# A change to a kernel

A Trainium2 kernel in Tile for eight cores. Each change is traced through the code before it is run; then its result is given, and at the end why.

## The inputs

From the reference program:

~~~python
D_MODEL = 1024
BATCH = 1
SEQ = 1024
DEPTH = 2
N_MIXERS = 2
HEAD_DIM = 64
ROPE_THETA = 500000.0
ROT_DIM = HEAD_DIM // 4
DIL_GROUPS = ((128, 1), (512, 4), (2048, 16))
DIL_HEADS = 4
N_DIL_HEADS = len(DIL_GROUPS) * DIL_HEADS
DIL_WIDTH = N_DIL_HEADS * HEAD_DIM
WIN_BLOCK = 64
MEM_LEN = 256
MEM_HEADS = 4
MEM_WIDTH = MEM_HEADS * HEAD_DIM
MLA_HEADS = 8
MLA_NOPE = 64
MLA_ROPE = 32
MLA_V = 64
Q_LORA = 256
KV_LORA = 128
MLA_Q_BLOCK = 128
N_GROUPS = 4
EXPERTS_PER_GROUP = 8
N_EXPERTS = N_GROUPS * EXPERTS_PER_GROUP
TOP_K = 2
D_EXPERT = 512
MOE_BLOCK = 128
LN_EPS = 1e-5
RMS_EPS = 1e-6
NEG_INF = -1e30
ALPHA = (2 * DEPTH) ** 0.25
BETA = (8 * DEPTH) ** -0.25
N_A_LAYERS = (DEPTH + 1) // 2
N_B_LAYERS = DEPTH // 2
A_IN_WIDTH = 3 * DIL_WIDTH + MEM_WIDTH
B_IN_WIDTH = Q_LORA + KV_LORA + MLA_ROPE + MEM_WIDTH
A_OUT_IN = DIL_HEADS * HEAD_DIM + MEM_WIDTH
B_OUT_IN = MLA_HEADS * MLA_V + MEM_WIDTH
kernel_name = "hybrid_dilated_mla_hmoe_encoder"
def setup_float32(seed: int = 0) -> dict:
    key = jax.random.key(0)
    ks = iter(jax.random.split(key, 32))
    def nrm(shape, scale):
        return jax.random.normal(next(ks), shape, jnp.float32) * scale
    D = D_MODEL
    return {
        "x": nrm((BATCH, SEQ, D), 1.0),
        "mem": nrm((BATCH, MEM_LEN, D), 1.0),
        "a_w_in": nrm((N_A_LAYERS, D, A_IN_WIDTH), D ** -0.5),
        "a_w_out": nrm((N_A_LAYERS, A_OUT_IN, D), A_OUT_IN ** -0.5 * BETA),
        "b_w_in": nrm((N_B_LAYERS, D, B_IN_WIDTH), D ** -0.5),
        "b_q_norm": 1.0 + nrm((N_B_LAYERS, Q_LORA), 0.02),
        "b_w_qb": nrm((N_B_LAYERS, Q_LORA, MLA_HEADS * (MLA_NOPE + MLA_ROPE)), Q_LORA ** -0.5),
        "b_kv_norm": 1.0 + nrm((N_B_LAYERS, KV_LORA), 0.02),
        "b_w_kvb": nrm((N_B_LAYERS, KV_LORA, MLA_HEADS * (MLA_NOPE + MLA_V)), KV_LORA ** -0.5),
        "b_w_out": nrm((N_B_LAYERS, B_OUT_IN, D), B_OUT_IN ** -0.5 * BETA),
        "mem_w_kv": nrm((DEPTH, D, 2 * MEM_WIDTH), D ** -0.5),
        "ln_mix_g": 1.0 + nrm((DEPTH, D), 0.02),
        "ln_mix_b": nrm((DEPTH, D), 0.02),
        "ln_ffn_g": 1.0 + nrm((DEPTH, D), 0.02),
        "ln_ffn_b": nrm((DEPTH, D), 0.02),
        "router_w_grp": nrm((DEPTH, D, N_GROUPS), D ** -0.5),
        "router_b_grp": nrm((DEPTH, N_GROUPS), 0.01),
        "router_w_exp": nrm((DEPTH, D, N_EXPERTS), D ** -0.5),
        "router_b_exp": nrm((DEPTH, N_EXPERTS), 0.01),
        "exp_w_gate": nrm((DEPTH, N_EXPERTS, D, D_EXPERT), D ** -0.5),
        "exp_w_up": nrm((DEPTH, N_EXPERTS, D, D_EXPERT), D ** -0.5),
        "exp_w_down": nrm((DEPTH, N_EXPERTS, D_EXPERT, D), D_EXPERT ** -0.5 * BETA),
    }
def setup_float32(seed=0):
    import zlib
    import numpy as np
    out = dict(_drawn_inputs(seed))
    spreads = {}
    factors = {'b_q_norm': 8.0, 'b_kv_norm': 8.0, 'router_b_grp': 7.754, 'router_b_exp': 7.27}
    for name, (base, spread) in spreads.items():
        noise = np.random.default_rng([zlib.crc32(name.encode()), seed]).standard_normal(out[name].shape)
        drawn = base * np.exp(spread * noise) if base else spread * noise
        out[name] = __import__('jax').numpy.asarray(drawn.astype(out[name].dtype))
    for name, factor in factors.items():
        out[name] = (out[name] * factor).astype(out[name].dtype)
    return out
def setup_inputs():
    return {k: jnp.asarray(v).astype(jnp.bfloat16) for k, v in setup_float32(0).items()}
~~~

## The kernel

This version passes the check below. Parts that the changes do not touch are left out, as marked.

~~~python
import math
from contextlib import ExitStack
import numpy as np
import concourse.bass as bass
from concourse import mybir
from concourse.replica_groups import get_cc_xor_peer_info
BF = mybir.dt.bfloat16
HF = mybir.dt.float16
F32 = mybir.dt.float32
U32 = mybir.dt.uint32
I32 = mybir.dt.int32
AF = mybir.ActivationFunctionType
ALU = mybir.AluOpType
AX = mybir.AxisListType
NEG = -1e30
ALPHA = 4.0 ** 0.25
C = 16
POS = 256
PARTS = ((0, 1), (1, 3))
G8 = [list(range(8))]
DBG = False
def input_shard_spec():
    return {}
def _consts():
# ... lines 25 to 61 left out
    c["iotac"] = POS + np.tile(np.arange(1, C + 1, dtype=np.float32), (128, 32))
    return c
def kernel(tc, ins, outs):
    with ExitStack() as es:
        _body(tc, ins, outs[0], es)
def _body(tc, ins, out, es):
# ... lines 68 to 73 left out
    def dump(name, ap):
        if DBG:
            d = nc.dram_tensor("dbg_" + name, list(ap.shape), ap.dtype, kind="ExternalOutput")
            nc.sync.dma_start(out=d[:], in_=ap)
# ... lines 78 to 81 left out
    def pa(shape, dt=F32, name="pa"):
        return ps.tile(shape, dt, tag="a", name=name)
    def pb(shape, dt=F32, name="pb"):
        return ps.tile(shape, dt, tag="b", name=name)
    def pbig(shape, dt=F32, name="pbig"):
        return ps.tile(shape, dt, tag="big", name=name)
    def P1(shape, dt=BF, name=None):
        return per.tile(shape, dt, name=name)
    flip = [0]
    def evac(out_, in_):
        flip[0] ^= 1
        if flip[0]:
            return nc.vector.tensor_copy(out=out_, in_=in_)
        return nc.scalar.activation(out=out_, in_=in_, func=AF.Copy)
    last = [None]
    def mm(o, l, r, start, stop, sk=False):
        last[0] = nc.tensor.matmul(o, lhsT=l, rhs=r, start=start, stop=stop, skip_group_check=sk)
    def after(ins_, other, sync=False):
        kind = mybir.DependencyClass.Sync if sync else mybir.DependencyClass.NoSync
        tc.add_manual_dep(ins_.ins, other.ins.name, mybir.DependencyInfo(kind, mybir.DependencyReason.DATA), reason="load order")
    def warm(n, dep=None):
        p = pa([128, 512], F32, "warm")
        for i in range(n):
            prev = last[0]
            mm(p[:], ones[:, 0:128], ones[:], True, True)
            if prev is not None:
                after(last[0], prev)
            if dep is not None:
                after(last[0], dep, True)
                dep = None
    chain = []
    def paced(out_, in_, small=False):
        d = nc.sync.dma_start(out=out_, in_=in_)
        if len(chain) > 1 and not small:
            after(d, chain[-2], True)
        if chain:
            after(d, chain[-1])
        chain.append(d)
        return d
    phA = ExitStack()
    pA = phA.enter_context(tc.sbuf_pool(name="pA", bufs=1))
# ... lines 123 to 128 left out
    wA = pS.tile([128, 8, 2560], BF, name="wA")
    wa = ins["a_w_in"][0].rearrange("(k p) f -> p k f", p=128)
    def ldw(eng, c0, c1, ka=0, kb=8):
        d = eng.dma_start(out=wA[:, ka:kb, c0:c1], in_=wa[:, ka:kb, c0:c1])
        if eng is nc.sync:
            after(d, xod)
# ... lines 135 to 139 left out
    xo = wk.tile([128, 1024], BF, tag="xres", name="xo")
# ... lines 141 to 144 left out
    warm(16)
    identh = P1([128, 128], HF, name="identh")
    nc.vector.tensor_copy(out=identh[:], in_=ident[:])
    rot = P1([128, 128], name="rot")
    after(nc.sync.dma_start(out=rot[:], in_=cst["rot"][:]), xod)
    ropa = pS.tile([128, 2, 128], HF, name="ropa")
# ... lines 151 to 159 left out
    memin = pA.tile([128, 2, 1024], BF, name="memin")
    after(nc.sync.dma_start(out=memin[:], in_=ins["mem"][0].rearrange("(a p) d -> p a d", p=128)), xod)
    wm0 = pA.tile([128, 8, 2, 64], BF, name="wm0")
    wm = ins["mem_w_kv"][0].rearrange("(k p) f -> p k f", p=128)
    nc.sync.dma_start(out=wm0[:, :, 0, :], in_=wm[:, :, bass.ds(h * 64, 64)])
    nc.sync.dma_start(out=wm0[:, :, 1, :], in_=wm[:, :, bass.ds(h * 64 + 256, 64)])
    masks = pA.tile([128, 4, 256], BF, name="masks")
    nc.sync.dma_start(out=masks[:], in_=cst["masks"][bass.ds(u, 1)].rearrange("o p (m f) -> p (o m) f", m=4))
# ... lines 168 to 173 left out
    wm1 = [pA.tile([128, 4, 512], BF, name="wm1_%d" % i) for i in range(2)]
    def load_more(dep):
        prev = dep
        def ld(o, i):
            nonlocal prev
            d = nc.sync.dma_start(out=o, in_=i)
            after(d, prev, prev is dep)
            prev = d
        for i in range(2):
            ld(wm1[i][:], ins["mem_w_kv"][1].rearrange("(k p) f -> p k f", p=128)[:, 4 * i:4 * i + 4, :])
        ld(awo[0:64], ins["a_w_out"][0, 0:256, :].rearrange("(h p) d -> p h d", p=64))
        ld(awo[64:128], ins["a_w_out"][0, 256:512, :].rearrange("(h p) d -> p h d", p=64))
# ... lines 186 to 189 left out
        nc.gpsimd.tensor_copy(out=iotau[:], in_=iota32[:])
        chain.append(prev)
    lnp = {}
    wr = {}
    br = {}
    def load_layer(l, ld=lambda o, i: nc.sync.dma_start(out=o, in_=i)):
        for nm in ("ln_mix_g", "ln_mix_b", "ln_ffn_g", "ln_ffn_b"):
            t = wk.tile([128, 1024], BF, tag=nm, name=nm, bufs=1)
            ld(t[:], ins[nm][l:l + 1, :].broadcast_to([128, 1024]))
            lnp[nm, l] = t
        t = wk.tile([128, 8, 40], BF, tag="wr", name="wr")
# ... lines 201 to 204 left out
        t = wk.tile([1, 40], BF, tag="br", name="br")
# ... lines 206 to 211 left out
    def load_experts(l, es_, dep=None, which=(0, 1, 2)):
        for e in es_:
            pool = wx if e < 3 else pX[0]
            if (l, e) not in wE:
                wE[l, e] = (pool.tile([128, 8, 512], BF, tag="wg", name="wg"), pool.tile([128, 8, 512], BF, tag="wu", name="wu"), pool.tile([128, 4, 1024], BF, tag="wd", name="wd"))
            for i in which:
                t = wE[l, e][i]
                n = t.shape[1] // 2
                src = ins[("exp_w_gate", "exp_w_up", "exp_w_down")[i]][l, bass.ds(pid * 4 + e, 1)].rearrange("o (k p) f -> p (o k) f", p=128)
                for i in range(2):
                    d = paced(t[:, n * i:n * i + n], src[:, n * i:n * i + n])
                    if dep is not None:
                        after(d, dep, True)
                        dep = None
    def xpose8(src, dst, dt=BF):
        p = pa([128, 8, 128], dt, "tp")
        for k in range(8):
            nc.tensor.transpose(p[:, k, :], src[:, 128 * k:128 * k + 128], (ident if dt == BF else identh)[:])
        evac(dst[:, 0:4], p[:, 0:4])
        evac(dst[:, 4:8], p[:, 4:8])
    def exchange(outs_, parts, pat, repeat=False):
        with tc.collective(replica_groups=G8, shared_outs=outs_, sems=len(outs_)) as cc:
            incs = []
            for sem, o, part in zip(cc.sems, outs_, parts):
                kw = {"repeat": pat} if repeat else {"rearrange": pat}
                incs.append(cc.remote_dma_broadcast_einops(o, part(), remote_sem=sem, **kw))
            for sem, o, inc in zip(cc.sems, outs_, incs):
                cc.wait_inc(sem, inc, acquire=[o])
    def a2a(o, i, pat, repeat=False):
        exchange([o], [lambda: i], pat, repeat)
    A2A = "R p S f -> S p R f"
    xaT = pS.tile([128, 8, 128], BF, name="xaT")
    xpose8(xo[:], xaT[:])
    skv = pS.tile([128, 4, 2, 2, 128], HF, name="skv")
    sq = pS.tile([128, 4, 2, 2, 64], HF, name="sq")
    sv = pS.tile([128, 4, 2, 128], HF, name="sv")
    qz = pA.tile([128, 4, 512], HF, name="qz")
    nc.gpsimd.memset(qz[:], 0.0)
    def proj(c0, c1):
        p = pb([128, 4, 128], F32, "proj")
        for hh in range(4):
            for k in range(8):
                for i, c in enumerate((c0, c1)):
                    mm(p[64 * i:64 * i + 64, hh, :], wA[:, k, c + 64 * hh:c + 64 * hh + 64], xaT[:, k, :], k == 0, k == 7, True)
        return p
    def halves(ap):
        return ap.rearrange("p h (w i) -> p h w i", w=2)
    def rope_raw(p, dst, rows):
        raw = pS.tile([128, 4, 128], HF, tag="ropr", name="ropr", bufs=3)
        nc.scalar.activation(out=raw[0:rows], in_=p[0:rows], func=AF.Copy)
        if rows < 128:
            nc.scalar.activation(out=dst[rows:128], in_=halves(p[rows:128]), func=AF.Copy)
        return raw
    def rope(raw, dst, rows):
        r = pa([128, 4, 128], F32, "rot")
        mm(r[0:rows], rot[0:rows, 0:rows], raw[0:rows], True, True)
        t = pS.tile([128, 4, 128], HF, tag="ropt", name="ropt", bufs=2)
        nc.vector.tensor_tensor(out=t[0:rows], in0=r[0:rows], in1=ropa[0:rows, 1, :].unsqueeze(1).to_broadcast([rows, 4, 128]), op=ALU.mult)
        nc.vector.tensor_tensor(out=raw[0:rows], in0=raw[0:rows], in1=ropa[0:rows, 0, :].unsqueeze(1).to_broadcast([rows, 4, 128]), op=ALU.mult)
        nc.vector.tensor_tensor(out=dst[0:rows], in0=halves(raw[0:rows]), in1=halves(t[0:rows]), op=ALU.add)
    rk = pA.tile([128, 8, 2, 128], HF, name="rk")
    rq = pA.tile([128, 8, 2, 64], HF, name="rq")
    rv = pA.tile([128, 8, 128], HF, name="rv")
# ... lines 275 to 277 left out
    def make_k():
        raws["k0"] = rope_raw(proj(768, 1024)[:], kdst[0], 128)
        raws["k1"] = rope_raw(proj(1280, 2048)[:], kdst[1], 64)
        rope(raws["k0"], kdst[0], 128)
        raws["q0"] = rope_raw(proj(0, 256)[:], qdst[0], 128)
        rope(raws["k1"], kdst[1], 64)
        for t in range(2):
            for w in range(2):
                nc.vector.tensor_copy(out=skv[:, :, 1, t, 64 * w:64 * w + 64], in_=kdst[t][:, :, 1 - w, :])
        return skv[:].rearrange("p h u t f -> p (h u) (t f)")
    def make_q():
        raws["q1"] = rope_raw(proj(512, 2304)[:], qdst[1], 64)
        rope(raws["q0"], qdst[0], 128)
        rope(raws["q1"], qdst[1], 64)
        return sq[:].rearrange("p h w t f -> p (h w) (t f)")
    vready = [None]
    def make_v():
        p = proj(1536, 1792)
        nc.scalar.activation(out=sv[:, :, 0, :], in_=p[:], func=AF.Copy)
        for w in range(2):
            vready[0] = nc.vector.tensor_copy(out=sv[:, :, 1, 64 * w:64 * w + 64], in_=p[:, :, 64 - 64 * w:128 - 64 * w])
        return sv[:].rearrange("p h u f -> p (h u) f")
    exchange([rk[:].rearrange("p r t f -> p r (t f)"), rq[:].rearrange("p r t f -> p r (t f)"), rv[:]], [make_k, make_q, make_v], A2A)
    phS.close()
    pV = phA.enter_context(tc.sbuf_pool(name="pV", bufs=1))
    awo = pV.tile([128, 4, 1024], BF, name="awo")
    load_more(vready[0])
    load_experts(0, [0, 1])
    load_experts(0, [2], None, (0,))
    vm = pA.tile([128, 2, 128], HF, name="vm")
    nc.gpsimd.memset(vm[:, :, 0:64], 1.0)
    kmT = pA.tile([128, 256], HF, name="kmT")
    nc.gpsimd.memset(kmT[0:64, :], 0.0)
    memT = pA.tile([128, 8, 256], BF, name="memT")
    for a in range(2):
        xpose8(memin[:, a, :], memT[:, :, 128 * a:128 * a + 128])
    p = pb([128, 256], F32, "pkm")
    for k in range(8):
        mm(p[64:128, :], wm0[:, k, 0, :], memT[:, k, :], k == 0, k == 7)
    evac(kmT[64:128, :], p[64:128, :])
    p = pb([128, 2, 64], F32, "pvm")
    for a in range(2):
        for k in range(8):
            mm(p[:, a, :], memT[:, k, 128 * a:128 * a + 128], wm0[:, k, 1, :], k == 0, k == 7)
    evac(vm[:, :, 64:128], p[:])
    kT = pA.tile([128, 2, 1088], HF, name="kT")
    for t in range(2):
        evac(kT[:, t, 64:1088].rearrange("p (w r i) -> p r w i", w=2, r=8), rk[:, :, t, :].rearrange("p r (w i) -> p r w i", w=2))
    nc.vector.tensor_copy(out=kT[:, 0, 0:64], in_=kT[:, 0, 1024:1088])
    for g in range(4):
        b = 64 * (g % 2)
        evac(qz[b:b + 64, g, :].rearrange("p (r i) -> p r i", r=8), rq[b:b + 64, :, g // 2, :])
    nm = pV.tile([128, 4, 4], BF, name="nm")
    q0 = qz[:, 0, :]
    qm = qz[:, 3, :]
    k0 = kT[:, 0, :]
    def mk(j):
        return masks[:, 0 if j == 0 else (2 if j == 3 else 1), :]
    k1v = kT[:, 0, 64:1088].rearrange("p (i r) -> p r i", r=4)
    q1v = qz[:, 1, :].rearrange("p (i r) -> p r i", r=4)
    k2v = kT[:, 1, 64:1088].rearrange("p (i r) -> p r i", r=16)
    q2v = qz[:, 2, :].rearrange("p (i r) -> p r i", r=16)
    s = pbig([128, 4, 256], F32, "s0")
    for j in range(4):
# ... lines 342 to 345 left out
    for r in range(4):
        mm(s[:, r, :], q1v[:, r, :], k1v[:, r, :], True, False)
        mm(s[:, r, :], ident[:], masks[:, 3, :], False, True)
    nc.vector.tensor_reduce(out=nm[:, 1, :], in_=s[:], axis=AX.X, op=ALU.max, negate=True)
    s2 = pb([128, 4, 64], F32, "s2")
    for b in range(4):
        for c in range(4):
            mm(s2[32 * c:32 * c + 32, b, :], q2v[:, 4 * b + c, :], k2v[:, 4 * b + c, :], True, True)
    nc.vector.tensor_reduce(out=nm[:, 2, :], in_=s2[:], axis=AX.X, op=ALU.max, negate=True)
    nMz = pV.tile([128, 512], BF, name="nMz")
    nc.gpsimd.memset(nMz[:], 0.0)
    ones0 = pV.tile([128, 128], BF, name="ones0")
    nc.gpsimd.memset(ones0[:], 0.0)
    nc.gpsimd.memset(ones0[0:1], 1.0)
    zero = pV.tile([128, 128], BF, name="zero")
    nc.gpsimd.memset(zero[:], 0.0)
    rowt = pV.tile([1, 512], F32, name="rowt")
    r0 = pa([1, 512], F32, "r0")
    for j in range(4):
        mm(r0[:, 128 * j:128 * j + 128], nm[:, 0, j:j + 1], ident[:], True, True)
    nc.scalar.activation(out=rowt[:], in_=r0[:], func=AF.Copy)
    r1 = pa([1, 512], F32, "r1")
    for r in range(4):
        mm(r1[:, r::4], nm[:, 1, r:r + 1], ident[:], True, True)
    nc.vector.tensor_tensor(out=rowt[:], in0=r1[:], in1=rowt[:], op=ALU.min)
    r2 = pa([1, 512], F32, "r2")
    for b in range(4):
        mm(r2[:].rearrange("p (i r) -> p r i", r=16)[:, 4 * b:4 * b + 4, :], nm[:, 2, b:b + 1], ident[:], True, True)
# ... lines 374 to 378 left out
    p0 = pV.tile([128, 4, 2, 128], HF, name="p0")
    s = pbig([128, 4, 2, 128], F32, "t0")
    for j in range(4):
        for t in range(2):
# ... lines 383 to 385 left out
            mm(o, ones0[:], nM[:, 128 * j:128 * j + 128], False, True)
    nc.scalar.activation(out=p0[:], in_=s[:], func=AF.Exp, scale=sc)
    s = pbig([128, 4, 256], F32, "sm")
    for j in range(4):
        mm(s[:, j, :], qm[:, 128 * j:128 * j + 128], kmT[:], True, True)
    nc.vector.tensor_reduce(out=nm[:, 3, :], in_=s[:], axis=AX.X, op=ALU.max, negate=True)
    p1 = pV.tile([128, 4, 2, 128], HF, name="p1")
    s = pbig([128, 4, 2, 128], F32, "t1")
    for r in range(4):
        for t in range(2):
            o = s[:, r, t, :]
            mm(o, k1v[:, r, 128 * t:128 * t + 128], q1v[:, r, :], True, False)
            mm(o, masks[:, 3, 128 * t:128 * t + 128], ident[:], False, False)
            mm(o, ones0[:], nM4[:, r, :], False, True)
    nc.scalar.activation(out=p1[:], in_=s[:], func=AF.Exp, scale=sc)
    vT = pA.tile([128, 1088], HF, name="vT")
    evac(vT[:, 64:1088].rearrange("p (w r i) -> p r w i", w=2, r=8), rv[:].rearrange("p r (w i) -> p r w i", w=2))
    nc.vector.tensor_copy(out=vT[:, 0:64], in_=vT[:, 1024:1088])
    v0 = pV.tile([128, 5, 128], HF, name="v0")
    v1 = pV.tile([128, 8, 128], HF, name="v1")
    v2 = pV.tile([128, 8, 128], HF, name="v2")
    for t in (v0, v1, v2):
        nc.gpsimd.memset(t[:, :, 64:128], 1.0)
    tv = pa([128, 8, 128], HF, "tv0")
    for j in range(5):
        nc.tensor.transpose(tv[:, j, :], vT[:, 128 * j:128 * j + 128], identh[:])
    evac(v0[:, :, 0:64], tv[:, 0:5, 0:64])
    tv = pa([128, 8, 128], HF, "tv1")
    for r in range(4):
        for t in range(2):
            c0 = 64 + 512 * t + r
            nc.tensor.transpose(tv[:, 2 * r + t, :], vT[:, c0:c0 + 509:4], identh[:])
    evac(v1[:, :, 0:64], tv[:, :, 64:128])
    tv = pa([128, 8, 128], HF, "tv2")
    for r in range(16):
        nc.tensor.transpose(tv[64 * (r % 2):64 * (r % 2) + 64, r // 2, :], kT[:, 1, 64 + r:64 + r + 1009:16], identh[:])
    evac(v2[:, :, 0:64], tv[:, :, 64:128])
    p2 = pV.tile([128, 8, 2, 32], HF, name="p2")
    nc.gpsimd.memset(p2[:], 0.0)
    s = pb([128, 8, 32], F32, "t2")
    for r in range(16):
        o = s[64 * (r % 2):64 * (r % 2) + 64, r // 2, :]
        mm(o, k2v[:, r, :], q2v[:, r, :], True, False)
        mm(o, ones0[:, 0:64], nM16[:, r, :], False, True)
    for i in range(2):
        nc.scalar.activation(out=p2[64 * i:64 * i + 64, :, i, :], in_=s[64 * i:64 * i + 64], func=AF.Exp, scale=sc)
    pm = pV.tile([128, 2, 512], HF, name="pm")
    s = pbig([128, 2, 512], F32, "tm")
    for t in range(2):
        for j in range(4):
            mm(s[:, t, 128 * j:128 * j + 128], kmT[:, 128 * t:128 * t + 128], qm[:, 128 * j:128 * j + 128], True, False)
            mm(s[:, t, 128 * j:128 * j + 128], nm[:, 3, j:j + 1].to_broadcast([128, 128]), ident[:], False, True)
    nc.scalar.activation(out=pm[:], in_=s[:], func=AF.Exp, scale=sc)
    snd = pV.tile([128, 8, 64], HF, name="snd")
    sndv = snd[:].rearrange("p s f -> p (s f)")
    am = pb([128, 512], F32, "am")
    for t in range(2):
        mm(am[:], vm[:, t, :], pm[:, t, :], t == 0, t == 1)
    rec = pV.tile([128, 512], F32, name="rec")
    nc.vector.reciprocal(out=rec[0:64], in_=am[0:64])
    nc.vector.scalar_tensor_tensor(out=sndv[64:128], in0=am[64:128], scalar=1.0 / ALPHA, in1=rec[0:64], op0=ALU.mult, op1=ALU.mult)
    ac = pa([128, 512], F32, "ac")
    acv4 = ac[:].rearrange("p (i r) -> p r i", r=4)
    acv16 = ac[:].rearrange("p (i r) -> p r i", r=16)
    mm(ac[:], zero[:], nM[:], True, False, True)
    for j in range(4):
        for t in range(2):
            mm(ac[:, 128 * j:128 * j + 128], v0[:, j + t, :], p0[:, j, t, :], False, False, True)
    for r in range(4):
        for t in range(2):
            mm(acv4[:, r, :], v1[:, 2 * r + t, :], p1[:, r, t, :], False, False, True)
    for m in range(8):
        mm(acv16[:, 2 * m:2 * m + 2, :], v2[:, m, :], p2[:, m], False, m == 7, True)
    dr = pV.tile([128, 512], F32, name="dr")
    nc.scalar.activation(out=dr[64:65], in_=ac[64:65], func=AF.Copy)
    one = pV.tile([128, 1], F32, name="one")
    nc.gpsimd.memset(one[:], 1.0)
    dc = pa([128, 4], F32, "dc")
    for j in range(4):
        mm(dc[:, j:j + 1], dr[64:65, 128 * j:128 * j + 128], one[64:65], True, True)
    rc = pV.tile([128, 4], F32, name="rc")
    nc.vector.reciprocal(out=rc[:], in_=dc[:])
    rch = pV.tile([128, 4], HF, name="rch")
    nc.vector.tensor_scalar(out=rch[:], in0=rc[:], scalar1=1.0 / ALPHA, scalar2=None, op0=ALU.mult)
    rb = pb([128, 512], F32, "rb")
    for j in range(4):
        mm(rb[0:64, 128 * j:128 * j + 128], rch[:, j:j + 1].to_broadcast([128, 64]), identh[:], True, True)
    acs = pV.tile([64, 512], F32, name="acs")
    nc.scalar.activation(out=acs[:], in_=ac[0:64], func=AF.Copy)
    nc.vector.tensor_tensor(out=sndv[0:64], in0=rb[0:64], in1=acs[:], op=ALU.mult)
    dump("snd", snd[:])
    km1 = P1([128, 2, 256], HF, name="km1")
    p = pb([128, 2, 256], F32, "pk1")
    for t in range(2):
        for k in range(8):
            mm(p[:, t, :], wm1[k // 4][:, k % 4, 128 * t:128 * t + 128], memT[:, k, :], k == 0, k == 7)
    evac(km1[:], p[:])
    vm1 = P1([128, 2, 256], HF, name="vm1")
    p = pb([128, 2, 256], F32, "pv1")
    for t in range(2):
        for k in range(8):
            mm(p[:, t, :], memT[:, k, 128 * t:128 * t + 128], wm1[k // 4][:, k % 4, 256:512], k == 0, k == 7)
    evac(vm1[:], p[:])
    rcvA = P1([128, 8, 64], HF, name="rcvA")
    a2a(rcvA[:], snd[:], A2A)
    def resid(ypsum, x_, sk=False):
        for b in range(2):
            mm(ypsum[:, b, :], (ident if x_.dtype == BF else identh)[:], x_[:, 512 * b:512 * b + 512], True, False, sk)
    def layernorm(ypsum, l, which, odt=HF):
        g = lnp[f"ln_{which}_g", l]
        b = lnp[f"ln_{which}_b", l]
        s = wk.tile([128, 1024], F32, tag="lns", name="lns", bufs=1)
        if odt == HF:
            warm(6)
        st = wk.tile([128, 2, 6], F32, tag="lnst", name="lnst")
        for i in range(2):
            nc.vector.bn_stats(out=st[:, i, :], in_=ypsum[:, i, :])
        mv = wk.tile([128, 2], F32, tag="lnmv", name="lnmv")
        nc.vector.bn_aggr(out=mv[:], in_=st[:])
        rs = wk.tile([128, 1], F32, tag="lnrs", name="lnrs")
        ve = wk.tile([128, 1], F32, tag="lnve", name="lnve")
        nc.vector.tensor_scalar(out=ve[:], in0=mv[:, 1:2], scalar1=1e-5 / ALPHA ** 2, scalar2=None, op0=ALU.add)
        pows[0] = nc.gpsimd.tensor_tensor(out=rs[:], in0=ve[:], in1=mhalf[:], op=ALU.pow)
        xr = wk.tile([128, 1024], odt, tag="xres", name="xn")
        for i in range(2):
            c = slice(512 * i, 512 * i + 512)
            mid = nc.vector.scalar_tensor_tensor(out=s[:, c], in0=ypsum[:, i, :], scalar=mv[:, 0:1], in1=g[:, c], op0=ALU.subtract, op1=ALU.mult)
            if i == 0 and odt == HF:
                warm(6, mid)
        u = wk.tile([128, 512], HF, tag="lnu", name="lnu", bufs=1)
        nc.scalar.activation(out=u[:], in_=s[:, 512:1024], func=AF.Copy, scale=rs[:, 0:1])
        nc.vector.scalar_tensor_tensor(out=xr[:, 0:512], in0=s[:, 0:512], scalar=rs[:, 0:1], in1=b[:, 0:512], op0=ALU.mult, op1=ALU.add)
        nc.vector.tensor_tensor(out=xr[:, 512:1024], in0=u[:], in1=b[:, 512:1024], op=ALU.add)
        return xr
    pows = [None]
    def fill(t, v):
        after(nc.gpsimd.memset(t, v), pows[0])
    def small(shape, dt, name):
        return wk.tile(shape, dt, tag=name, name=name, bufs=1)
    late = []
    def moe(xb, l, hook=None, hook1=None, hook2=None):
        with tc.sbuf_pool(name="pM", bufs=1) as pM:
            return moe_(xb, l, pM, hook, hook1, hook2)
    def moe_(xb, l, pM, hook, hook1, hook2):
        xoT = small([128, 8, 128], HF, "xoT")
        xpose8(xb[:], xoT[:], HF)
        pl = pb([128, 40], F32, "pl")
        for k in range(8):
            mm(pl[:], xoT[:, k, :], wr[l][:, k, :], k == 0, False)
# ... lines 535 to 539 left out
        gne = small([128, 4], F32, "gne")
        nc.vector.tensor_tensor(out=gne[:], in0=iotau[:, 0:4], in1=gi[:, 0:1].to_broadcast([128, 4]), op=ALU.not_equal)
        t32 = small([128, 4, 8], F32, "t32")
        nc.vector.scalar_tensor_tensor(out=t32[:], in0=gne[:].unsqueeze(2).to_broadcast([128, 4, 8]), scalar=NEG, in1=pl[:, 8:40].rearrange("p (g e) -> p g e", e=8), op0=ALU.mult, op1=ALU.add)
        e8 = small([128, 8], F32, "e8")
        ei = small([128, 8], U32, "ei")
        nc.vector.max_with_indices(out_max=e8[:], out_indices=ei[:], in_=t32[:].rearrange("p g e -> p (g e)"))
        m0 = small([128, 32], F32, "m0")
        nc.vector.tensor_tensor(out=m0[:], in0=iotau[:], in1=ei[:, 0:1].to_broadcast([128, 32]), op=ALU.is_equal)
        m1 = small([128, 32], F32, "m1")
        nc.vector.tensor_tensor(out=m1[:], in0=iotau[:], in1=ei[:, 1:2].to_broadcast([128, 32]), op=ALU.is_equal)
        M = small([128, 32], BF, "M")
        nc.vector.tensor_tensor(out=M[:], in0=m0[:], in1=m1[:], op=ALU.add)
        pp = pb([128, 2, 32], F32, "pp")
        mm(pp[:, 0, :], triu[:], M[:], True, True)
        mm(pp[:, 1, :], ones[:, 0:128], M[:], True, True)
# ... lines 556 to 558 left out
        for a, n in PARTS:
            nc.vector.tensor_tensor(
                out=Pm[:].rearrange("p (s e) j -> p s e j", e=4)[:, :, a:a + n, :],
                in0=iotac[:].rearrange("p (s e) j -> p s e j", e=4)[:, :, a:a + n, :],
                in1=pp[:, 0, :].rearrange("p (s e) -> p s e", e=4)[:, :, a:a + n].unsqueeze(3).to_broadcast([128, 8, n, C]), op=ALU.is_equal)
        ng = small([128, 1], F32, "ng")
        gex = small([128, 4], F32, "gex")
        gs = small([128, 1], F32, "gs")
        dsnd = pM.tile([128, 8, 8, 4 * C], HF, tag="xs", name="dsnd")
        drcv = pM.tile([128, 8, 8, 4 * C], HF, tag="drcv", name="drcv")
        def section(t, a, n):
            return t[:].rearrange("p s k f -> p (s k f)")[:, 64 * C * a:64 * C * (a + n)].rearrange("p (s k f) -> p s k f", s=8, k=8)
# ... lines 571 to 609 left out
        nc.vector.reciprocal(out=pg[:, 0:1], in_=dn[:])
# ... lines 611 to 621 left out
        WT = small([128, 4, 128], HF, "WT")
        fw = [pM.tile([128, 8, 512], BF, tag="fg", name="fg"), pM.tile([128, 8, 512], BF, tag="fu", name="fu"), pM.tile([128, 4, 1024], BF, tag="fd", name="fd")]
        def load_over(fx, which=(0, 1, 2)):
            for i in which:
                t, nm = fw[i], ("exp_w_gate", "exp_w_up", "exp_w_down")[i]
                nc.gpsimd.tensor_copy(out=t[0:1, 0, 0:1], in_=tail)
                nc.sync.dma_start(out=t[:], in_=ins[nm][l, bass.ds(fx, 1)].rearrange("o (k p) f -> p (o k) f", p=128))
# ... lines 629 to 645 left out
        def gather_over():
            px = pb([128, 8, C], F32, "px")
            for k in range(8):
                mm(px[:, k, :], xb[:, 128 * k:128 * k + 128], sel[:, 0, :], True, True)
            nc.vector.tensor_copy(out=xg[:], in_=px[:])
            pt = pa([C, 128], HF, "pt")
            nc.tensor.transpose(pt[:], sel[:, 1, :], identh[:])
            nc.vector.tensor_copy(out=sgT[:], in_=pt[:])
        def ffn_over(po, between=lambda: None, behind=lambda: None):
            hl = small([128, 4, C], HF, "hl")
            for fp in range(2):
# ... lines 657 to 689 left out
        ysnd = pM.tile([128, 4, 1024], HF, tag="xs", name="ysnd")
        yrcv = pM.tile([128, 4, 1024], HF, tag="yrcv", name="yrcv")
        def expert(e):
            wg, wu, wd = wE[l, e]
            hT = wx.tile([128, 4, C, 8], HF, tag="hT", name="hT", bufs=2)
            for fp in range(2):
                pg_ = (pa if fp % 2 else pb)([128, 2, 2, 8, C], F32, "gu")
                for i in range(2):
                    f = 2 * fp + i
# ... lines 699 to 701 left out
                sg = wk.tile([128, 2, 8, C], HF, tag="sg", name="sg")
                nc.scalar.activation(out=sg[:], in_=pg_[:, 0], func=AF.Silu)
                for i in range(2):
                    nc.vector.tensor_tensor(out=hT[:, 2 * fp + i].rearrange("p j r -> p r j"), in0=pg_[:, 1, i], in1=sg[:, i], op=ALU.mult)
            for b in range(2):
                py = (pa if b else pb)([128, 512], F32, "py")
                for f in range(4):
                    mm(py[:], hT[:, f, :, :].rearrange("p j r -> p (j r)"), wd[:, f, 512 * b:512 * b + 512], f == 0, f == 3)
                evac(ysnd[:, e, 512 * b:512 * b + 512], py[:])
        def returns(a, n):
            for e in range(a, a + n):
                expert(e)
                if e == 0:
                    wp = pa([128, 8, 128], HF, "tpw")
                    for t in range(4):
                        nc.tensor.transpose(wp[:, t, :], Wt[:, t].rearrange("p r q -> p (r q)"), identh[:])
                    evac(WT[:], wp[:, 0:4, :])
                if e == 1:
                    with tc.If(nr > 0):
                        gather_over()
            return ysnd[:, a:a + n]
        RET = ((0, 2), (2, 1), (3, 1))
        exchange([yrcv[:, a:a + n] for a, n in RET], [lambda a=a, n=n: returns(a, n) for a, n in RET], "R (q S) t d -> S (R q) t d")
        po = pbig([128, 2, 512], F32, "po")
        resid(po, xb, True)
        if l == 0:
            gt = per.tile([1, 1], BF, name="gt")
            late.append(nc.vector.tensor_copy(out=gt[:], in_=yrcv[0:1, 3, 0:1]))
        def mix(t):
            for b in range(2):
                prev = last[0]
                mm(po[:, b, :], WT[:, t, :], yrcv[:, t, 512 * b:512 * b + 512], False, t == 3, True)
                if prev is not None:
                    after(last[0], prev)
        def early():
            for t in range(3):
                mix(t)
        with tc.If(nr > 0) as cmp:
            ffn_over(po, early, lambda: mix(3))
            with tc.If(nr > 1):
                with tc.For_i(1, nr, 1):
# ... lines 743 to 750 left out
        with cmp.Else():
            last[0] = None
            early()
            warm(7)
            mix(3)
        return po
    py = pbig([128, 2, 512], F32, "pya")
    resid(py, xo)
    for b in range(2):
        for hh in range(4):
            mm(py[:, b, :], rcvA[:, 2 * hh:2 * hh + 2, :].rearrange("p u f -> p (u f)"), awo[:, hh, 512 * b:512 * b + 512], False, hh == 3)
    phA.close()
    pX[0] = es.enter_context(tc.sbuf_pool(name="pX", bufs=1))
    pW = es.enter_context(tc.sbuf_pool(name="pW", bufs=1))
    bwi = pW.tile([128, 8, 672], BF, name="bwi")
    agr = pW.tile([128, 8, 4, 128], HF, name="agr")
    wqb = pW.tile([128, 2, 128], HF, name="wqb")
    wqr = pW.tile([128, 2, 96], BF, name="wqr")
    wkv = pW.tile([128, 128], HF, name="wkv")
    wkr = pW.tile([128, 128], BF, name="wkr")
    nrm = pW.tile([128, 3], BF, name="nrm")
    nrmf = pW.tile([128, 3], F32, name="nrmf")
    ropq = pW.tile([128, 1024], HF, name="ropq")
    ropk = pW.tile([128, 32], F32, name="ropk")
    def load_rest(dep):
        load_experts(0, [2], dep, (1, 2))
        load_experts(0, [3], None, (0, 1))
    def load_b():
        for i in range(4):
            paced(bwi[:, 2 * i:2 * i + 2], ins["b_w_in"][0].rearrange("(k p) f -> p k f", p=128)[:, 2 * i:2 * i + 2])
        paced(nrm[:, 0:2], ins["b_q_norm"][0].rearrange("(k p) -> p k", p=128), True)
        paced(nrm[:, 2:3], ins["b_kv_norm"][0].rearrange("(k p) -> p k", p=128), True)
        paced(wqr[:], ins["b_w_qb"][0].rearrange("(k p) f -> p k f", p=128)[:, :, bass.ds(pid * 96, 96)], True)
        paced(wkr[:], ins["b_w_kvb"][0][:, bass.ds(pid * 128, 128)], True)
        paced(ropk[:], cst["ropek"][bass.ds(pid, 1)].rearrange("o p f -> p (o f)"), True)
        paced(ropq[64:128], cst["ropeq"][:], True)
    x1 = layernorm(py, 0, "mix")
    dump("x1", x1[:])
    po = moe(x1, 0, load_rest, lambda: load_experts(0, [3], None, (2,)), load_b)
    chain.clear()
    load_experts(1, [0], late[0])
    x2 = layernorm(po, 0, "ffn")
    dump("x2", x2[:])
    phB = ExitStack()
    pB = phB.enter_context(tc.sbuf_pool(name="pB2", bufs=1))
    x2T = small([128, 8, 128], HF, "xoT")
    xpose8(x2[:], x2T[:], HF)
    pj = pbig([128, 2, 512], F32, "pj")
    for k in range(8):
        mm(pj[:, 0, 0:416], x2T[:, k, :], bwi[:, k, 0:416], k == 0, k == 7)
    ags = pB.tile([128, 4, 128], HF, name="ags")
    fill(ags[:, 3, :], 0.0)
    sqj = pB.tile([128, 256], BF, name="sqj")
    ssq = pB.tile([128, 2], F32, name="ssq")
    nc.scalar.activation(out=sqj[:], in_=pj[:, 0, 0:256], func=AF.Square, accum_out=ssq[:, 0:1])
    nc.scalar.activation(out=sqj[:, 0:128], in_=pj[:, 0, 256:384], func=AF.Square, accum_out=ssq[:, 1:2])
    rr = pB.tile([128, 2], F32, name="rr")
    nc.vector.tensor_scalar(out=rr[:, 0:1], in0=ssq[:, 0:1], scalar1=1.0 / 256, scalar2=1e-6, op0=ALU.mult, op1=ALU.add)
    nc.vector.tensor_scalar(out=rr[:, 1:2], in0=ssq[:, 1:2], scalar1=1.0 / 128, scalar2=1e-6, op0=ALU.mult, op1=ALU.add)
    ri = pB.tile([128, 2], F32, name="ri")
    nc.gpsimd.tensor_tensor(out=ri[:], in0=rr[:], in1=mhalf[:].to_broadcast([128, 2]), op=ALU.pow)
    cn = pB.tile([128, 416], HF, name="cn")
    nc.vector.tensor_scalar(out=cn[:, 0:256], in0=pj[:, 0, 0:256], scalar1=ri[:, 0:1], scalar2=None, op0=ALU.mult)
    nc.scalar.activation(out=cn[:, 256:384], in_=pj[:, 0, 256:384], func=AF.Copy, scale=ri[:, 1:2])
    kt_ = pB.tile([128, 4, 16], F32, name="kt_")
    t1 = pj[:, 0, 384:400]
# ... lines 817 to 822 left out
    nc.vector.tensor_tensor(out=cn[:, 400:416], in0=kt_[:, 2, :], in1=kt_[:, 3, :], op=ALU.add)
    tp = pa([128, 8, 128], HF, "tpc")
    for k in range(3):
        nc.tensor.transpose(tp[:, k, :], cn[:, 128 * k:128 * k + 128], identh[:])
    nc.tensor.transpose(tp[0:32, 3, :], cn[:, 384:416], identh[:])
    packed = nc.vector.tensor_copy(out=ags[:, 0:3, :], in_=tp[:, 0:3, :])
    sent = nc.scalar.activation(out=ags[0:32, 3, :], in_=tp[0:32, 3, :], func=AF.Copy)
    bwo = pB.tile([128, 4, 1024], BF, name="bwo")
    bwm = pB.tile([128, 2, 1024], BF, name="bwm")
    a2a(agr[:].rearrange("p r k f -> p r (k f)"), ags[:].rearrange("p k f -> p (k f)"), "R p f -> S p R f", repeat=True)
    after(nc.vector.tensor_copy(out=nrmf[:], in_=nrm[:]), packed)
# ... lines 834 to 841 left out
    for i in range(2):
        paced(bwm[:, i:i + 1], ins["b_w_out"][0, 512:768, :].rearrange("(h p) d -> p h d", p=128)[:, i:i + 1])
    load_layer(1, lambda o, i: paced(o, i, True))
    load_experts(1, [2])
    for k in range(8):
        mm(pj[:, 1, 0:256], x2T[:, k, :], bwi[:, k, 416:672], k == 0, k == 7)
    qmb = pB.tile([128, 256], HF, name="qmb")
    nc.scalar.activation(out=qmb[:], in_=pj[:, 1, 0:256], func=AF.Copy)
    tp = pa([128, 8, 128], HF, "tpq")
    for k in range(2):
        nc.tensor.transpose(tp[:, k, :], qmb[:, 128 * k:128 * k + 128], identh[:])
    qmT = pB.tile([128, 2, 128], HF, name="qmT")
    nc.vector.tensor_copy(out=qmT[:], in_=tp[:, 0:2, :])
# ... lines 855 to 858 left out
    nmx = pB.tile([128, 4], F32, name="nmx")
    nc.vector.tensor_reduce(out=nmx[:], in_=sm[:], axis=AX.X, op=ALU.max, negate=True)
    nc.vector.tensor_scalar(out=nmx[:], in0=nmx[:], scalar1=0.125, scalar2=None, op0=ALU.mult)
    pmb = pB.tile([128, 4, 256], HF, name="pmb")
    den = pB.tile([128, 4], F32, name="den")
    for hh in range(4):
        pex = nc.scalar.activation(out=pmb[:, hh, :], in_=sm[:, hh, :], func=AF.Exp, scale=0.125, bias=nmx[:, hh:hh + 1], accum_out=den[:, hh:hh + 1])
    kTb = pB.tile([128, 1024], HF, name="kTb")
    qTb = pB.tile([128, 1024], HF, name="qTb")
# ... lines 868 to 871 left out
    tmp = pB.tile([128, 1024], HF, name="tmpq")
    def queries(c):
        p = pb([128, 512], F32, "pq")
        for k in range(2):
            prev = last[0]
            mm(p[:], wqb[:, k, :], agr[:, 4 * c:4 * c + 4, k, :], k == 0, k == 1)
            after(last[0], prev)
        nc.scalar.activation(out=qTb[0:64, 512 * c:512 * c + 512], in_=p[0:64], func=AF.Copy)
        return p
    def rope_q(eng, c0, c1, src):
        cs = slice(c0, c1)
        eng.tensor_tensor(out=tmp[64:128, cs], in0=src, in1=ropq[64:128, cs], op=ALU.mult)
        nc.vector.tensor_tensor(out=qTb[64:96, cs], in0=tmp[64:96, cs], in1=tmp[96:128, cs], op=ALU.add)
    def keys(c, copy):
        p = pa([128, 512], F32, "pkk")
        mm(p[0:64], wkv[:, 0:64], agr[:, 4 * c:4 * c + 4, 2, :], True, True)
        copy(kTb[0:64, 512 * c:512 * c + 512], p[0:64])
# ... lines 889 to 893 left out
    zeroh = pB.tile([128, 128], HF, name="zeroh")
    fill(zeroh[:], 0.0)
    nmb = pB.tile([128, 8], BF, name="nmb")
    def qmax(qb):
        s = pbig([128, 2, 512], F32, "sb")
        for c in range(2):
            mm(s[:, c, :], qTb[:, 128 * qb:128 * qb + 128], kTb[:, 512 * c:512 * c + 512], True, True)
        nc.vector.tensor_reduce(out=nmb[:, qb:qb + 1], in_=s[:].rearrange("p b f -> p (b f)"), axis=AX.X, op=ALU.max, negate=True)
    def maxrow(g):
        rw = pa([128, 256], F32, "rw")
        for j in range(2):
            mm(rw[96:97, 128 * j:128 * j + 128], nmb[:, 2 * g + j:2 * g + j + 1], ident[:], True, True)
        nc.scalar.activation(out=qTb[96:97, 256 * g:256 * g + 256], in_=rw[96:97, :], func=AF.Copy, scale=1.0 / 64)
    oS = pB.tile([128, 8, 64], HF, name="oS")
    pTb = pB.tile([128, 2, 8, 256], HF, name="pTb")
    recb = pB.tile([128, 4, 2], F32, name="recb")
    vb = pB.tile([128, 8, 65], HF, name="vb")
    fill(vb[:, :, 64:65], 1.0)
    def probs(g, i):
        s = pa([128, 2, 256], F32, "s2b")
        for r in range(2):
            mm(s[:, r, :], kTb[:, 256 * i + 128 * r:256 * i + 128 * r + 128], qTb[:, 256 * g:256 * g + 256], True, True)
        nc.scalar.activation(out=pTb[:, g % 2, 2 * i:2 * i + 2, :], in_=s[:], func=AF.Exp, scale=96 ** -0.5)
    def values(g, i, acc):
        for r in (2 * i, 2 * i + 1):
            for j in range(2):
                mm(acc[:, j, :], pTb[:, g % 2, r, 128 * j:128 * j + 128], vb[:, r, :], False, r == 7 and j == 1, True)
    def norm(g, acc):
        nc.vector.reciprocal(out=recb[:, g, :], in_=acc[:, :, 64])
        return nc.vector.scalar_tensor_tensor(out=oS[:, 2 * g:2 * g + 2, :], in0=acc[:, :, 0:64], scalar=1.0 / ALPHA, in1=recb[:, g, :].unsqueeze(2).to_broadcast([128, 2, 64]), op0=ALU.mult, op1=ALU.mult)
# ... lines 924 to 938 left out
    def drain(n):
        nonlocal done
        g, i = divmod(n, 4)
        if i == 0:
            accs[g] = pb([128, 2, 65], F32, "acc")
            mm(accs[g][:].rearrange("p j f -> p (j f)"), zeroh[:], vb[:, 0:2, :].rearrange("p j f -> p (j f)"), True, False, True)
        values(g, i, accs[g])
        if i == 3:
            done = norm(g, accs[g])
# ... lines 948 to 960 left out
    rcvB = pB.tile([128, 8, 64], HF, name="rcvB")
    a2a(rcvB[:], oS[:], A2A)
    load_experts(1, [3], done)
    def mem_probs():
        after(nc.vector.reciprocal(out=den[:], in_=den[:]), done)
        for hh in range(4):
            nc.vector.tensor_scalar(out=pmb[:, hh, :], in0=pmb[:, hh, :], scalar1=den[:, hh:hh + 1], scalar2=1.0 / ALPHA, op0=ALU.mult, op1=ALU.mult)
        tp = pa([128, 8, 128], HF, "tpm")
        for i in range(8):
            nc.tensor.transpose(tp[:, i, :], pmb[:, i // 2, 128 * (i % 2):128 * (i % 2) + 128], identh[:])
        pmT = pB.tile([128, 8, 128], HF, name="pmT")
        nc.vector.tensor_copy(out=pmT[:], in_=tp[:])
        return pmT
    def mem_values(pmT):
        mo = pb([128, 2, 128], F32, "mo")
        for hh in range(4):
            b = 64 * (hh % 2)
            for t in range(2):
                mm(mo[b:b + 64, hh // 2, :], vm1[:, t, 64 * hh:64 * hh + 64], pmT[:, 4 * (hh % 2) + 2 * (hh // 2) + t, :], t == 0, t == 1, True)
        moT = pB.tile([128, 2, 128], HF, name="moT")
        nc.vector.tensor_copy(out=moT[:], in_=mo[:])
        return moT
    moT = mem_values(mem_probs())
    py = pbig([128, 2, 512], F32, "pyb")
# ... lines 985 to 988 left out
    rcvB2 = pB.tile([128, 4, 128], HF, name="rcvB2")
# ... lines 990 to 1002 left out
    land = [wx.tile([128, 4, 1024], BF, tag=("wg", "wu", "wd")[r % 3], name="land") for r in range(7)]
# ... lines 1004 to 1022 left out
~~~

## The check

Each version is built for the chip and then run in the instruction-level simulator with its race detector on. The run must end, and the outputs must be finite and agree with the reference within bounds. A version can fail by a data race, a semaphore race, a deadlock, NaN or inf, wrong values, a read of memory that it has not written, or a refusal by the build. The simulator fills memory that was never written with NaN and refuses most reads of bytes that still belong to an earlier tile. Tile gives a tile its slot at its first write; tiles of one tag take their slots in the order in which the code first writes them, while other ready work may be reordered; a deadlock over slots is found when the kernel is built. The race detector takes semaphore waits and drains, with what follows from them, as order. Queue order serves between TensorE's matmuls and transposes, except in the row-tile case below; on another engine it does not order a compute instruction's write after an earlier compute instruction's read, whatever the distance. It also counts as data races, when nothing orders them, two engines on one PSUM bank and 32-partition quadrant, reads included; two matmuls from different row tiles of one tiling mode into one bank and quadrant; and two Pool instructions in which different Q7 cores both read or both write the same 16 partitions, the cores being counted from each operand's start partition. A wait on an engine's compute instruction covers its earlier compute instructions. Most reads of SBUF or PSUM bytes last written under another tensor's name are refused, padding included.

## Change 1, to the kernel above

~~~diff
--- before.py
+++ after.py
@@ -99,7 +99,11 @@
     def after(ins_, other, sync=False):
         kind = mybir.DependencyClass.Sync if sync else mybir.DependencyClass.NoSync
         tc.add_manual_dep(ins_.ins, other.ins.name, mybir.DependencyInfo(kind, mybir.DependencyReason.DATA), reason="load order")
+    fillers = []
     def warm(n, dep=None):
+        if fillers:
+            fillers.pop(0)()
+            return
         p = pa([128, 512], F32, "warm")
         for i in range(n):
             prev = last[0]
@@ -223,7 +227,11 @@
                     if dep is not None:
                         after(d, dep, True)
                         dep = None
-    def xpose8(src, dst, dt=BF):
+    def acopy(out_, in_):
+        return nc.scalar.activation(out=out_, in_=in_, func=AF.Copy)
+    def vcopy(out_, in_):
+        return nc.vector.tensor_copy(out=out_, in_=in_)
+    def xpose8(src, dst, dt=BF, evac=evac):
         p = pa([128, 8, 128], dt, "tp")
         for k in range(8):
             nc.tensor.transpose(p[:, k, :], src[:, 128 * k:128 * k + 128], (ident if dt == BF else identh)[:])
@@ -310,23 +318,14 @@
     nc.gpsimd.memset(kmT[0:64, :], 0.0)
     memT = pA.tile([128, 8, 256], BF, name="memT")
     for a in range(2):
-        xpose8(memin[:, a, :], memT[:, :, 128 * a:128 * a + 128])
-    p = pb([128, 256], F32, "pkm")
-    for k in range(8):
-        mm(p[64:128, :], wm0[:, k, 0, :], memT[:, k, :], k == 0, k == 7)
-    evac(kmT[64:128, :], p[64:128, :])
-    p = pb([128, 2, 64], F32, "pvm")
-    for a in range(2):
-        for k in range(8):
-            mm(p[:, a, :], memT[:, k, 128 * a:128 * a + 128], wm0[:, k, 1, :], k == 0, k == 7)
-    evac(vm[:, :, 64:128], p[:])
+        xpose8(memin[:, a, :], memT[:, :, 128 * a:128 * a + 128], evac=acopy)
     kT = pA.tile([128, 2, 1088], HF, name="kT")
     for t in range(2):
-        evac(kT[:, t, 64:1088].rearrange("p (w r i) -> p r w i", w=2, r=8), rk[:, :, t, :].rearrange("p r (w i) -> p r w i", w=2))
+        vcopy(kT[:, t, 64:1088].rearrange("p (w r i) -> p r w i", w=2, r=8), rk[:, :, t, :].rearrange("p r (w i) -> p r w i", w=2))
     nc.vector.tensor_copy(out=kT[:, 0, 0:64], in_=kT[:, 0, 1024:1088])
     for g in range(4):
         b = 64 * (g % 2)
-        evac(qz[b:b + 64, g, :].rearrange("p (r i) -> p r i", r=8), rq[b:b + 64, :, g // 2, :])
+        vcopy(qz[b:b + 64, g, :].rearrange("p (r i) -> p r i", r=8), rq[b:b + 64, :, g // 2, :])
     nm = pV.tile([128, 4, 4], BF, name="nm")
     q0 = qz[:, 0, :]
     qm = qz[:, 3, :]
@@ -352,6 +351,15 @@
         for c in range(4):
             mm(s2[32 * c:32 * c + 32, b, :], q2v[:, 4 * b + c, :], k2v[:, 4 * b + c, :], True, True)
     nc.vector.tensor_reduce(out=nm[:, 2, :], in_=s2[:], axis=AX.X, op=ALU.max, negate=True)
+    p = pb([128, 256], F32, "pkm")
+    for k in range(8):
+        mm(p[64:128, :], wm0[:, k, 0, :], memT[:, k, :], k == 0, k == 7)
+    acopy(kmT[64:128, :], p[64:128, :])
+    p = pb([128, 2, 64], F32, "pvm")
+    for a in range(2):
+        for k in range(8):
+            mm(p[:, a, :], memT[:, k, 128 * a:128 * a + 128], wm0[:, k, 1, :], k == 0, k == 7)
+    acopy(vm[:, :, 64:128], p[:])
     nMz = pV.tile([128, 512], BF, name="nMz")
     nc.gpsimd.memset(nMz[:], 0.0)
     ones0 = pV.tile([128, 128], BF, name="ones0")
@@ -399,7 +407,7 @@
             mm(o, ones0[:], nM4[:, r, :], False, True)
     nc.scalar.activation(out=p1[:], in_=s[:], func=AF.Exp, scale=sc)
     vT = pA.tile([128, 1088], HF, name="vT")
-    evac(vT[:, 64:1088].rearrange("p (w r i) -> p r w i", w=2, r=8), rv[:].rearrange("p r (w i) -> p r w i", w=2))
+    vcopy(vT[:, 64:1088].rearrange("p (w r i) -> p r w i", w=2, r=8), rv[:].rearrange("p r (w i) -> p r w i", w=2))
     nc.vector.tensor_copy(out=vT[:, 0:64], in_=vT[:, 1024:1088])
     v0 = pV.tile([128, 5, 128], HF, name="v0")
     v1 = pV.tile([128, 8, 128], HF, name="v1")
@@ -441,9 +449,10 @@
     am = pb([128, 512], F32, "am")
     for t in range(2):
         mm(am[:], vm[:, t, :], pm[:, t, :], t == 0, t == 1)
-    rec = pV.tile([128, 512], F32, name="rec")
-    nc.vector.reciprocal(out=rec[0:64], in_=am[0:64])
-    nc.vector.scalar_tensor_tensor(out=sndv[64:128], in0=am[64:128], scalar=1.0 / ALPHA, in1=rec[0:64], op0=ALU.mult, op1=ALU.mult)
+    acs = pV.tile([128, 512], F32, name="acs")
+    dr = pV.tile([128, 512], HF, name="dr")
+    nc.vector.tensor_copy(out=dr[0:1], in_=am[0:1])
+    acopy(acs[64:128], am[64:128])
     ac = pa([128, 512], F32, "ac")
     acv4 = ac[:].rearrange("p (i r) -> p r i", r=4)
     acv16 = ac[:].rearrange("p (i r) -> p r i", r=16)
@@ -456,23 +465,23 @@
             mm(acv4[:, r, :], v1[:, 2 * r + t, :], p1[:, r, t, :], False, False, True)
     for m in range(8):
         mm(acv16[:, 2 * m:2 * m + 2, :], v2[:, m, :], p2[:, m], False, m == 7, True)
-    dr = pV.tile([128, 512], F32, name="dr")
-    nc.scalar.activation(out=dr[64:65], in_=ac[64:65], func=AF.Copy)
-    one = pV.tile([128, 1], F32, name="one")
+    acopy(dr[64:65], ac[64:65])
+    one = pV.tile([128, 1], HF, name="one")
     nc.gpsimd.memset(one[:], 1.0)
-    dc = pa([128, 4], F32, "dc")
-    for j in range(4):
-        mm(dc[:, j:j + 1], dr[64:65, 128 * j:128 * j + 128], one[64:65], True, True)
-    rc = pV.tile([128, 4], F32, name="rc")
+    dc = pa([128, 8], F32, "dc")
+    for i, b in ((1, 0), (0, 64)):
+        for j in range(4):
+            mm(dc[:, 4 * i + j:4 * i + j + 1], dr[b:b + 1, 128 * j:128 * j + 128], one[b:b + 1], True, True)
+    rc = pV.tile([128, 8], F32, name="rc")
     nc.vector.reciprocal(out=rc[:], in_=dc[:])
-    rch = pV.tile([128, 4], HF, name="rch")
+    rch = pV.tile([128, 8], HF, name="rch")
     nc.vector.tensor_scalar(out=rch[:], in0=rc[:], scalar1=1.0 / ALPHA, scalar2=None, op0=ALU.mult)
     rb = pb([128, 512], F32, "rb")
-    for j in range(4):
-        mm(rb[0:64, 128 * j:128 * j + 128], rch[:, j:j + 1].to_broadcast([128, 64]), identh[:], True, True)
-    acs = pV.tile([64, 512], F32, name="acs")
-    nc.scalar.activation(out=acs[:], in_=ac[0:64], func=AF.Copy)
-    nc.vector.tensor_tensor(out=sndv[0:64], in0=rb[0:64], in1=acs[:], op=ALU.mult)
+    for i in range(2):
+        for j in range(4):
+            mm(rb[64 * i:64 * i + 64, 128 * j:128 * j + 128], rch[:, 4 * i + j:4 * i + j + 1].to_broadcast([128, 64]), identh[:], True, True)
+    acopy(acs[0:64], ac[0:64])
+    nc.vector.tensor_tensor(out=sndv, in0=rb[:], in1=acs[:], op=ALU.mult)
     dump("snd", snd[:])
     km1 = P1([128, 2, 256], HF, name="km1")
     p = pb([128, 2, 256], F32, "pk1")
@@ -481,11 +490,14 @@
             mm(p[:, t, :], wm1[k // 4][:, k % 4, 128 * t:128 * t + 128], memT[:, k, :], k == 0, k == 7)
     evac(km1[:], p[:])
     vm1 = P1([128, 2, 256], HF, name="vm1")
-    p = pb([128, 2, 256], F32, "pv1")
-    for t in range(2):
+    held = []
+    def vm1_part(t):
+        if t == 0:
+            held.append(pb([128, 2, 256], F32, "pv1"))
         for k in range(8):
-            mm(p[:, t, :], memT[:, k, 128 * t:128 * t + 128], wm1[k // 4][:, k % 4, 256:512], k == 0, k == 7)
-    evac(vm1[:], p[:])
+            mm(held[0][:, t, :], memT[:, k, 128 * t:128 * t + 128], wm1[k // 4][:, k % 4, 256:512], k == 0, k == 7)
+    def vm1_end():
+        acopy(vm1[:], held[0][:])
     rcvA = P1([128, 8, 64], HF, name="rcvA")
     a2a(rcvA[:], snd[:], A2A)
     def resid(ypsum, x_, sk=False):
@@ -759,6 +771,9 @@
     for b in range(2):
         for hh in range(4):
             mm(py[:, b, :], rcvA[:, 2 * hh:2 * hh + 2, :].rearrange("p u f -> p (u f)"), awo[:, hh, 512 * b:512 * b + 512], False, hh == 3)
+    fillers += [lambda: vm1_part(0), lambda: vm1_part(1)]
+    x1 = layernorm(py, 0, "mix")
+    vm1_end()
     phA.close()
     pX[0] = es.enter_context(tc.sbuf_pool(name="pX", bufs=1))
     pW = es.enter_context(tc.sbuf_pool(name="pW", bufs=1))
@@ -784,7 +799,6 @@
         paced(wkr[:], ins["b_w_kvb"][0][:, bass.ds(pid * 128, 128)], True)
         paced(ropk[:], cst["ropek"][bass.ds(pid, 1)].rearrange("o p f -> p (o f)"), True)
         paced(ropq[64:128], cst["ropeq"][:], True)
-    x1 = layernorm(py, 0, "mix")
     dump("x1", x1[:])
     po = moe(x1, 0, load_rest, lambda: load_experts(0, [3], None, (2,)), load_b)
     chain.clear()
~~~

### Trace

1. The diff, hunk by hunk.
 - `warm`: a `fillers` list; if non-empty, one closure runs in place of the ones-matmuls.
 - `acopy` (ScalarE), `vcopy` (VectorE); `xpose8` takes an `evac` argument.
 - The pkm and pvm blocks (tag "b") move behind the s2 reduction; `kT`, `qz`, `vT` are filled by `vcopy`.
 - `rec` and its two VectorE operations go; `acs` becomes [128, 512]; `dr` becomes HF and is written in row 0 from `am`.
 - `dr` row 64 comes from `ac`; `one` becomes HF; `dc` grows to [128, 8], fed from rows 0 and 64; `rc`, `rch` grow to 8 columns; `rb` fills 128 partitions; a single multiply fills `sndv`.
 - pv1 becomes `vm1_part(t)` and `vm1_end`.
 - `layernorm(py, 0, "mix")` moves before `phA.close()`, with two fillers.

2. `warm` and `fillers`. The list is empty at `warm(16)`, so that call is unchanged. It receives two closures just before `x1 = layernorm(py, 0, "mix")`. With `odt` HF, layernorm calls `warm(6)` and then, at i = 0, `warm(6, mid)`: two pops, vm1_part(0) and vm1_part(1). The list is empty for all later calls. The dropped `dep` on `mid` was pacing only. Closed by the count of two against two.

3. pv1. Part 0 executes `held.append(pb([128, 2, 256], F32, "pv1"))`, 2 KiB, one bank. Part 1 writes `held[0][:, 1, :]` of the same tile, and `vm1_end` copies it whole. Does another "b" tile have to be obtained in between? The layernorm body calls no `pb`, so the slot cannot be waited on in a circle. The first chain of 8 ends before the second begins, so the second `start` in that bank clears bits of a finished sum only. `memT` and `wm1` lie in pA, and `phA.close()` now follows `vm1_end()`. `vm1` is in the persistent pool and is written before `mem_values` reads it.

4. Layernorm earlier. Its tiles come from `wk`, not from a pool that closes with phA. It reads `lnp`, `mhalf` and `py`. `load_layer` for layer 0 stands in left-out lines, but the old call followed only `phA.close()`, pool openings, tile creations and function definitions, so the data it needs had to be queued before that point already. Nothing of pX or pW is touched by it.

5. The pkm move. `kmT[64:128]` is written after the s2 reduction; its first reader is `mm(s[:, j, :], qm[...], kmT[:], ...)` in the "sm" block, later in the code. `kmT[0:64]` is still set by the GpSimd memset. `vm[:, :, 64:128]` is first read by `am`, later still. The "b" order s2, pkm, pvm, t2 has each tile read before a later one must reuse its slot. Closed.

6. `acopy` and `vcopy`. Both halves of xpose8's p share one 2 KiB bank; with `acopy` both reads are ScalarE's. The skipped `evac` calls alter the `flip` parity, so later copies may change engine; each remains a legal PSUM or SBUF read by ScalarE or VectorE, and Tile serialises two engines within a tile's bank. The SBUF-to-SBUF `vcopy` calls keep the shapes.

7. `dr`, `acs`. `vm[:, :, 0:64]` is 1.0, so every row 0..63 of `am` is the memory denominator: row 0 serves. `am[64:128]` holds the numerators, to `acs[64:128]`. In `ac` rows 64..127 are denominators, rows 0..63 numerators. Fp16 holds sums of exponentials not far above 1 each over at most a few hundred keys, with a relative rounding near 2^-11. Only rows 0 and 64 of `dr` are read, and both are written. `one` is memset over 128 partitions. Dtypes match.

8. Mapping through `dc`. The pairs are (i=1, b=0) then (i=0, b=64). First trip: `dc[:, 4]` from `dr[0:1, 0:128]`; the fourth: `dc[:, 7]`; the fifth: `dc[:, 0]` from `dr[64:65, 0:128]`; the last: `dc[:, 3]`. `rch` columns 0..3 (dilated) go to `rb[0:64]`, columns 4..7 (memory) to `rb[64:128]`. This matches `acs`. The final multiply has one PSUM input and one SBUF input, both starting at partition 0. Values are right if every matmul lands. The `rb` matmuls contract over 128 partitions and differ by output quadrants only, so they share no row tile problem.

9. Are the `dc` matmuls ordered among themselves? Each contracts over one partition: the first four start at SBUF partition 0, the next four at 64. The Trainium skill's TensorE page states that the row of the tile position follows from where `lhsT`/`rhs` start in SBUF. So the groups use row tile 0 and row tile 64, with a contraction of 1 and 128 output columns in both, that is the same tile shape. All eight write `dc`, [128, 8] fp32, 32 bytes in one bank, across all four quadrants. The PSUM page says different row tiles must not access one bank at the same time, that software has to synchronise them, and that at 1-2 columns the result is silently wrong sums. Queue order does not serve here.

10. Does something else order them? The row-64 group reads `dr[64:65]`, so it waits on `acopy(dr[64:65], ac[64:65])`, which waits on the last `ac` matmul. The row-0 group reads `dr[0:1]`, from `nc.vector.tensor_copy(out=dr[0:1], in_=am[0:1])`. If the row-0 group were issued before the last `ac` matmul, the ScalarE wait would cover it. But `dc` is a "a" tile first written after `ac`, its matmuls stand after all 25 of `ac`'s in the code, and `ac`'s inputs (p0, p1, p2, the v tiles) are made before `pm`, which `am` already needed. The likely queue is therefore am, ac, row-0 group, row-64 group. Then ScalarE's wait ends at `ac`, and no reader of `dc` runs between the groups: `reciprocal(out=rc[:], in_=dc[:])` comes after all eight. Tile gives two TensorE instructions queue order only. The pair stays unordered, although in time the ScalarE copy would separate them.

11. Was such a pair present before? The old `dc` used only `dr[64:65]`, four matmuls of a single row tile. The new row-0 group creates the mix.

12. Weighing. Steps 2 to 8 leave values, slots and lifetimes sound. The fault met first is in `dc`: matmuls from row tiles 0 and 64 into one bank and all its quadrants, ordered by nothing but the queue. It would escape only if the row-0 group is queued ahead of the last `ac` matmul, or if the two one-row operands are not taken as one tiling mode. The forecast is a data race reported on `dc`.

Verdict before the run: it fails with a data race (chance of passing: 23 in 100).

### Result

The version failed with a data race.

~~~text
concourse.bass_interp.WorkerRaceCondition: Worker process crashed during simulation: 1 (exit code 1), 2 (exit code 1), 3 (exit code 1), 4 (exit code 1), 5 (exit code 1), 6 (exit code 1), 7 (exit code 1), 8 (exit code 1)
Worker 1 raised bass_rust.PsumBankConflict: PSUM bank conflict (core 0): PE WRITE(dc_948) and the earlier PE WRITE(dc_948) both use PSUM bank 1, partitions 0-31, and nothing orders them: the earlier instruction is PE instruction #1188 and engine PE is only synchronized with PE instructions through #1176. PSUM collision: two Tensor Engine matmuls from different row tiles (stationary operands at SBUF partitions 0 and 64, tiling mode 32x128) write the same PSUM bank quadrant (partitions 0-127 and 0-127) without ordering. The PE array runs different row tiles of one tiling mode concurrently; on tr [cut]
Prior Instruction I-952 :  PE Matmult out=[dt.float32@dc_948_set+7:[[8, 128], [1, 1]]] in=[dt.float16@one_946_set:[[1, 1], [1, 1]], dt.float16@dr_916_set+384:[[512, 1], [1, 128]]] start_tensor_calc=True stop_tensor_calc=True tile_size=(32, 128) tile_position=(0, 0) ldweights=False  layer=timed_kernel
Current Instruction I-953 :  PE Matmult out=[dt.float32@dc_948_set:[[8, 128], [1, 1]]] in=[dt.float16@one_946_set+64:[[1, 1], [1, 1]], dt.float16@dr_916_set+32768:[[512, 1], [1, 128]]] start_tensor_calc=True stop_tensor_calc=True tile_size=(32, 128) tile_position=(64, 0) ldweights=False  layer=timed_kernel
Prior Instruction Traceback:
File "kernel.py", line 66, in kernel
_body(tc, ins, outs[0], es)
File "kernel.py", line 474, in _body
mm(dc[:, 4 * i + j:4 * i + j + 1], dr[b:b + 1, 128 * j:128 * j + 128], one[b:b + 1], True, True)
File "kernel.py", line 98, in mm
last[0] = nc.tensor.matmul(o, lhsT=l, rhs=r, start=start, stop=stop, skip_group_check=sk)
~~~

## Trying a fix

Step 9 found it. I-952, the last row-0 matmul, writes `dc` column 7 at tile position (0, 0); I-953 writes column 0 at (64, 0), one bank. PE #1188 is ordered only through #1176. The text is cut at "on tr". All eight matmuls need one row tile.

~~~diff
--- before.py
+++ after.py
@@ -451,6 +451,6 @@
         mm(am[:], vm[:, t, :], pm[:, t, :], t == 0, t == 1)
     acs = pV.tile([128, 512], F32, name="acs")
-    dr = pV.tile([128, 512], HF, name="dr")
-    nc.vector.tensor_copy(out=dr[0:1], in_=am[0:1])
+    dr = pV.tile([128, 2, 512], HF, name="dr")
+    nc.vector.tensor_copy(out=dr[64:65, 1, :], in_=am[0:1])
     acopy(acs[64:128], am[64:128])
     ac = pa([128, 512], F32, "ac")
@@ -466,11 +466,11 @@
     for m in range(8):
         mm(acv16[:, 2 * m:2 * m + 2, :], v2[:, m, :], p2[:, m], False, m == 7, True)
-    acopy(dr[64:65], ac[64:65])
+    acopy(dr[64:65, 0, :], ac[64:65])
     one = pV.tile([128, 1], HF, name="one")
     nc.gpsimd.memset(one[:], 1.0)
     dc = pa([128, 8], F32, "dc")
-    for i, b in ((1, 0), (0, 64)):
+    for i in (1, 0):
         for j in range(4):
-            mm(dc[:, 4 * i + j:4 * i + j + 1], dr[b:b + 1, 128 * j:128 * j + 128], one[b:b + 1], True, True)
+            mm(dc[:, 4 * i + j:4 * i + j + 1], dr[64:65, i, 128 * j:128 * j + 128], one[64:65], True, True)
     rc = pV.tile([128, 8], F32, name="rc")
     nc.vector.reciprocal(out=rc[:], in_=dc[:])
~~~

Both denominators now lie in partition 64 of `dr`, so all eight `dc` matmuls use row tile 64 and queue order serves. The VectorE copy moves one row from partition 0 to 64, a shift that the old `scalar_tensor_tensor` also made. `dr` grows from 1 KiB to 2 KiB per partition, the size it had before the change, while `rec` is gone. The column mapping is unchanged. The remaining risk is a later fault, in the fillers or the earlier layernorm, that this one hid. Chance of passing: 80 in 100.

The patched version passed the check.

The run confirms that with one row tile the race on `dc` is gone and that no second fault was hidden in the simulator; the patched version was not run on a chip. The patch cures the fault with no wait written into the code. "PE #1188 is ordered only through #1176" misreads the message: #1188 is the earlier matmul, I-952, and it is the order known to I-953 that reaches only through #1176. "All eight matmuls need one row tile" is too strong: a bank for each group, or a wait between them, would also serve.

## Why change 1 failed

The deciding rule stands in the message and on the Trainium skill's PSUM page: matmuls from different row tiles of one tiling mode must not write one bank and 32-partition quadrant at the same time, and software must order them. Before the change the kernel read only `dr[64:65]`, so its `dc` matmuls shared one row tile and queue order served.

A chip is exposed too: the page reports silently wrong sums at 1-2 columns, and these outputs are one column wide. Whether these two would overlap in time there was not tested.

The trace in hindsight. The forecast was right, for the right cause. Step 9 decided it. Step 10's likely queue order is borne out in the part that matters: the last `ac` matmul did not come after the row-0 group, since I-953's wait covers that matmul yet stops short of the group's last one. The message does not show where `am` stood.

Step 10's count of 25 `ac` matmuls holds: 1 + 4·2 + 4·2 + 8. One clause of that step is unsupported: "in time the ScalarE copy would separate them". That copy waits on `ac` and not on the row-0 group, so nothing makes it end after that group, and the run does not time it. Step 4 rested on left-out loads. The patched version settles the doubts of steps 2 to 8 in the simulator only.

To carry over. When a change adds matmuls whose operands start at another SBUF partition with a short contraction, compare the row tile and tiling mode of every matmul that writes the same PSUM bank and 32-partition quadrant, and look, between two of one tiling mode whose row tiles differ, for an order which comes from waits or drains and not from the queue alone.
